# A change to a kernel

A Trainium2 kernel in raw Bass. Each change is traced through the code before it is run; then its result is given, and at the end why.

## The inputs

From the reference program:

~~~python
D_MODEL = 1024
BATCH = 1
SEQ = 512
DEPTH = 1
N_META = 16
M_HEADS = 4
M_HEAD_DIM = D_MODEL // 8
M_WIDTH = M_HEADS * M_HEAD_DIM
M_CHUNK = 64
CONV_WIDTH = 4
A_HEADS = 8
A_HEAD_DIM = D_MODEL // 16
A_WIDTH = A_HEADS * A_HEAD_DIM
KV_RANK = D_MODEL // 8
IDX_HEADS = 4
IDX_DIM = 64
IDX_SCALE = (IDX_HEADS * IDX_DIM) ** -0.5
TOPK_MAX = 256
Q_BLOCK = 128
REL_BUCKETS = 32
REL_MAX_EXACT = 16
REL_MAX_DIST = 128
N_EXPERTS = 16
N_GROUPS = 4
TOPK_EXPERTS = 2
D_EXPERT = D_MODEL // 2
DN_ALPHA = (2 * DEPTH) ** 0.25
DN_BETA = (8 * DEPTH) ** -0.25
IN_SPLITS = (M_WIDTH, M_WIDTH, M_WIDTH, M_WIDTH, M_HEADS, M_HEADS,
             A_WIDTH, KV_RANK, IDX_HEADS * IDX_DIM, IDX_DIM, IDX_HEADS,
             D_MODEL, D_MODEL)
N_IN = sum(IN_SPLITS)
kernel_name = 'hybrid_mlstm_dsa_moe_deepnorm'
_drawn_inputs = setup_inputs
def setup_inputs(seed: int = 0) -> dict:
    key = jax.random.key(seed)
    ks = jax.random.split(key, 26)
    nrm = lambda k, shape, s: jax.random.normal(k, shape, jnp.float32) * s
    gain = lambda k, shape: 1.0 + nrm(k, shape, 0.02)
    L, D, E = DEPTH, D_MODEL, N_EXPERTS
    b_if = jnp.concatenate([nrm(ks[5], (L, M_HEADS), 0.1),
                            jnp.linspace(3.0, 6.0, M_HEADS)[None] + nrm(ks[6], (L, M_HEADS), 0.1)], axis=-1)
    return {
        'x': nrm(ks[0], (BATCH, SEQ, D), 1.0),
        'meta_tokens': nrm(ks[1], (N_META, D), 1.0),
        'ln_in_g': gain(ks[2], (D,)),
        'ln_in_b': nrm(ks[3], (D,), 0.02),
        'w_in': nrm(ks[4], (L, D, N_IN), D ** -0.5),
        'conv_w': nrm(ks[7], (L, CONV_WIDTH, 2 * M_WIDTH), CONV_WIDTH ** -0.5),
        'b_if': b_if,
        'mnorm_g': gain(ks[8], (L, M_WIDTH)),
        'kv_norm_g': gain(ks[9], (L, KV_RANK)),
        'w_uk': nrm(ks[10], (L, A_HEADS, KV_RANK, A_HEAD_DIM), KV_RANK ** -0.5),
        'w_uv': nrm(ks[11], (L, A_HEADS, KV_RANK, A_HEAD_DIM), KV_RANK ** -0.5),
        'w_branch_m': nrm(ks[12], (L, M_WIDTH, D), M_WIDTH ** -0.5),
        'w_branch_a': nrm(ks[13], (L, A_WIDTH, D), A_WIDTH ** -0.5),
        'w_out': nrm(ks[14], (L, D, D), D ** -0.5 * DN_BETA),
        'ln1_g': gain(ks[15], (L, D)),
        'ln1_b': nrm(ks[16], (L, D), 0.02),
        'w_router': nrm(ks[17], (D, E), D ** -0.5),
        'b_router': nrm(ks[18], (E,), 0.01),
        'w_gate': nrm(ks[19], (L, E, D, D_EXPERT), D ** -0.5),
        'w_up': nrm(ks[20], (L, E, D, D_EXPERT), D ** -0.5),
        'w_down': nrm(ks[21], (L, E, D_EXPERT, D), D_EXPERT ** -0.5 * DN_BETA),
        'ln2_g': gain(ks[22], (L, D)),
        'ln2_b': nrm(ks[23], (L, D), 0.02),
        'rel_bias': nrm(ks[24], (REL_BUCKETS, A_HEADS), 0.2),
    }
def setup_inputs(seed=0):
    import zlib
    import numpy as np
    out = dict(_drawn_inputs(seed))
    spreads = {}
    factors = {'mnorm_g': 4.464, 'kv_norm_g': 4.53, 'ln2_g': 2.823, 'ln2_b': 2.909}
    for name, (base, spread) in spreads.items():
        noise = np.random.default_rng([zlib.crc32(name.encode()), seed]).standard_normal(out[name].shape)
        drawn = base * np.exp(spread * noise) if base else spread * noise
        out[name] = jnp.asarray(drawn.astype(out[name].dtype))
    for name, factor in factors.items():
        out[name] = (out[name] * factor).astype(out[name].dtype)
    return out
~~~

## The kernel

This version passes the check below. Parts that the changes do not touch are left out, as marked.

~~~python
import math
from contextlib import ExitStack
import numpy as np
import concourse.bass as bass
from concourse import mybir
F32 = mybir.dt.float32
F32R = mybir.dt.float32r
F16 = mybir.dt.float16
BF16 = mybir.dt.bfloat16
I32 = mybir.dt.int32
U32 = mybir.dt.uint32
ALU = mybir.AluOpType
ACT = mybir.ActivationFunctionType
AX = mybir.AxisListType
P = 128
D = 1024
KC = D // P
S = 512
TT = S // P
META = 16
T = META + S
MH = 4
MW = MH * P
CONV = 4
AH, AD = 8, 64
R = 128
# ... lines 27 to 46 left out
STRIP = T
HALF = T // 2
# ... lines 49 to 64 left out
def build(nc, a, onehot, router_const, entries, no_token, slot_numbers, out, h_dram, table_dram, h1_dram, list_dram, y_dram):
    w_in = a["w_in"][0].rearrange("(c p) n -> p c n", p=P)
    with ExitStack() as ctx:
        base = 16640
        def at(name, shape, dtype, kb):
            return nc.alloc_sbuf_tensor_at(name, shape, dtype, offset=base + int(kb * 1024))
        def sem(name):
            return ctx.enter_context(nc.semaphore(name))
# ... lines 73 to 76 left out
        def little(name, shape, dtype=F32):
            nonlocal small_at
            n = int(np.prod(shape[1:])) * (2 if dtype in (BF16, F16) else 4)
            t = at(name, shape, dtype, small_at)
            small_at += -(-n // 32) * 32 / 1024
            assert small_at <= 62, small_at
            return t
        ident = little("ident", [P, P])
# ... lines 85 to 105 left out
        rsum = little("rsum", [P, AH])
# ... lines 107 to 111 left out
        hscl = little("hscl", [P, TT * MH])
        total2 = little("total2", [P, TT])
        negmu2 = little("negmu2", [P, TT])
        spread2 = little("spread2", [P, TT])
        var2 = little("var2", [P, TT])
        relb = little("relb", [BUCKETS, AH])
        tri_rank = little("tri_rank", [P, P], BF16)
        ones_b = little("ones_b", [P, P], BF16)
        mv1 = little("mv1", [P, TT, 2])
        rstd1 = little("rstd1", [P, TT])
        brout = little("brout", [P, NE])
        rconst = little("rconst", [P, 2 * NE + GROUPS])
# ... lines 124 to 133 left out
        A0 = 62.0
        hT_hi = at("hT_hi", [P, KC, T], F32R, A0)
        hT_lo = at("hT_lo", [P, KC, T], F32R, A0 + 16.5)
        kT = at("kT", [P, MH, T], F32, A0 + 34)
# ... lines 138 to 152 stand in the diff
        cacc = at("cacc", [P, 2, T], F32, A0 + 106.25)
        dw = at("dw", [P, 2, (TT * (TT + 1) // 2) * P + S], F32, A0 + 94)
        md = at("md", [P, S], F32, A0 + 108)
        qidxT = at("qidxT", [P, IH // 2, S], F32, A0 + 110.5)
        kidx2 = at("kidx2", [P, T], F32, A0 + 114.5)
        score = at("score", [P, S], F32, A0 + 116.5625)
        smallT = at("smallT", [P, T], F32, A0 + 118.625)
        c_tok = at("c_tok", [P, TT + 1, R], F32, A0 + 120.75)
        cT = at("cT", [P, T], F32, A0 + 123.25)
# ... lines 162 to 176 stand in the diff
        gates = [at(f"gate{i}", [P, S], F32, A0 + (69.5 + 2 * i if i < 12 else 108 + 2 * (i - 12))) for i in range(2 * KC)]
        hm_hi = at("hm_hi", [P, MH, S], F32R, A0 + 34)
        hm_lo = at("hm_lo", [P, MH, S], F32R, A0 + 42)
# ... lines 180 to 215 left out
        low = [ctx.enter_context(nc.psum_tensor(f"low{i}", [P, 1024], F32)) for i in range(2)]
        bank = [low[0][:, 0:512], low[0][:, 512:1024], low[1][:, 0:512], low[1][:, 512:1024]]
        wide = [ctx.enter_context(nc.psum_tensor(f"wide{i}", [P, 1024], F32)) for i in range(2)]
        bank += [wide[0][:, 0:512], wide[0][:, 512:1024], wide[1][:, 0:512], wide[1][:, 512:1024]]
        names = """
            const_done vec_step act_step pool_step zero_done
            table_in wuk_loaded table_done table_out strips_loaded
            load_consts load_late
            var_ready rstd_ready xn_ready xt_done hi_x lo_x affine_m xm_ready shift_ready h_ready h_stored
            hi_ready lo_ready
            block_done block_out kv_done kv_out
# ... lines 227 to 236 stand in the diff
            late_consts z_added var1_ready rstd1_ready h1t_done h1t_used h1t_out h1_ready h1_stored gained
            router_done scores_ready chosen_ready  dest_ready  listed lists_loaded lists_ready
            m_hi_ready m_lo_ready m_used xe_done xe_hi_ready xe_lo_ready gate_ready hid_ready hd_done
# ... lines 240 to 256 left out
        U_GATE = len(units)
        GATE_ORDER = [6, 7, 0, 1, 2, 3, 4, 5]
# ... lines 259 to 261 left out
        for half in range(2):
            for name in ("w_branch_m", "w_branch_a"):
                w = a[name][0].rearrange("(k p) n -> p k n", p=P)
                units.append([(w[:, :, half * 512:half * 512 + 512], 0, 512)])
        U_OUT = len(units)
        w_out = a["w_out"][0].rearrange("(k p) n -> p k n", p=P)
        for half in range(2):
            for kh in range(2):
                units.append([(w_out[:, kh * 4:kh * 4 + 4, half * 512:half * 512 + 512], 0, 512)])
# ... lines 271 to 283 stand in the diff
            if u == 0:
                return q["kv_done"], 1
            if u < U_GATE:
                return q["block_done"], B_QI + 2 * u
            if u < U_BR:
                return q["block_done"], gate_block(u - U_GATE) + 2
# ... lines 290 to 292 left out
        def expert_unit(e, part):
            if part < 4:
                w = a["w_gate" if part < 2 else "w_up"][0]
                half = w[bass.ds(e, 1), (part % 2) * (D // 2):(part % 2 + 1) * (D // 2), :]
                return half.rearrange("o (k p) n -> p (o k) n", p=P)
            half = a["w_down"][0][bass.ds(e, 1), :, (part % 2) * (D // 2):(part % 2 + 1) * (D // 2)]
# ... lines 299 to 301 left out
        def both_halves(t):
            return t.rearrange("p (x y) -> p x y", x=2)[:, :, 0:HALF]
        def in_halves(t):
            return t.rearrange("p (x y) -> p x y", x=2)
        def logits_at(m):
            qb = m // AH
            if qb < TT - 1:
                return bank[4 + m % 4][:, 0:META + P * (qb + 1)]
            return wide[m % 2][:, 512 - META:512 + S]
        block = ctx.enter_context(nc.Block())
        @block.sync
        def _(sp):
# ... lines 314 to 341 left out
            for u in range(RAW + 1, U_GATE):
                load(u)
                if u == 4:
# ... lines 345 to 350 stand in the diff
            for stored in table_stored:
                sp.wait_ge(stored, 16 * AH // 2)
            for h in range(AH):
# ... lines 354 to 360 stand in the diff
                    sp.wait_ge(q["heads_lo"], 2 * MH)
                    for i in range(TT):
                        sp.dma_start(h1[:, i, :], h_dram[i * P:(i + 1) * P, :]).then_inc(q["h_loaded"], 16)
# ... lines 364 to 414 left out
        def _(pool):
            step = Chain(pool, q["pool_step"])
            nc.gpsimd.memset(raw[:, 0, :], 0.0).then_inc(q["zero_done"], 1)
            pool.wait_ge(q["zero_done"], 1)
            step(nc.gpsimd.memset(mhalf[:, :], -0.5))
            step(nc.gpsimd.memset(css[:, :], 1.0))
            step(nc.gpsimd.memset(ones_b[:, :], 1.0))
            step(nc.gpsimd.memset(tri_rank[:, :], 1.0))
            step(nc.gpsimd.affine_select(out=tri_rank[:, :], in_=tri_rank[:, :], compare_op=ALU.is_ge, fill=0.0,
                                         base=-1, pattern=[[1, P]], channel_multiplier=-1))
            step(nc.gpsimd.memset(ident[:, :], 0.0))
            step(nc.gpsimd.affine_select(out=ident[:, :], in_=ident[:, :], compare_op=ALU.not_equal, fill=1.0,
                                         base=0, pattern=[[-1, P]], channel_multiplier=1))
            nc.gpsimd.tensor_copy(ident_b[:, :], ident[:, :]).then_inc(q["const_done"], 1)
# ... lines 429 to 437 left out
            step(nc.gpsimd.affine_select(out=tri_qs[:, :], in_=tri_qs[:, :], compare_op=ALU.is_ge, fill=NOT_CAUSAL,
                                         base=0, pattern=[[-1, P]], channel_multiplier=1))
            step(nc.gpsimd.memset(tri_st[:, :], 0.0))
            step(nc.gpsimd.affine_select(out=tri_st[:, :], in_=tri_st[:, :], compare_op=ALU.is_ge, fill=NEG_MASK,
                                         base=0, pattern=[[1, P]], channel_multiplier=-1))
            step(nc.gpsimd.memset(mask[:, 0:P], 0.0))
            step(nc.gpsimd.affine_select(out=mask[:, 0:P], in_=mask[:, 0:P], compare_op=ALU.is_ge, fill=NEG_MASK,
                                         base=0, pattern=[[-1, P]], channel_multiplier=1))
# ... lines 446 to 459 left out
            for stored in table_stored:
                pool.wait_ge(stored, 16 * AH // 2)
# ... lines 462 to 542 left out
        def _(act):
            step = Chain(act, q["act_step"])
            def split_hi(u):
# ... lines 546 to 548 left out
                nc.scalar.activation(w_hi[:, u % SPL, :], raw[:, u % RAW, :], ACT.Copy).then_inc(q["hi_ready"], 1)
            def tables_out(h0):
                for h in (h0, h0 + 1):
# ... lines 552 to 554 left out
                    nc.scalar.activation(ftab[:, h % 4, :], wide[h % 2][:, 0:FX], ACT.Copy).then_inc(q["table_out"], 1)
# ... lines 556 to 560 left out
            for i in range(TT):
                act.wait_ge(q["shift_ready"], i + 1)
                nc.scalar.activation(xn[:, i, :], xn[:, i, :], ACT.Identity, bias=shift0[:, i:i + 1], scale=rstd[:, i:i + 1]).then_inc(q["xn_ready"], 1)
            split_hi(0)
            act.wait_ge(q["load_consts"], 16 * 2)
            for c in range(KC):
                act.wait_ge(q["xt_done"], c + 1)
                if c % 2:
                    nc.scalar.activation(hT_hi[:, c, META:T], bank[4 + c % 4][:, :], ACT.Identity,
                                         bias=lnb[:, c:c + 1], scale=lng[:, c:c + 1]).then_inc(q["hi_x"], 1)
# ... lines 571 to 575 left out
                nc.scalar.activation(hT_hi[:, c, META:T], tmpT[:, c % 2, :], ACT.Copy).then_inc(q["hi_x"], 1)
            act.wait_ge(q["affine_m"], 1)
            nc.scalar.activation(hT_hi[:, :, 0:META], tmpM[:, :, :], ACT.Copy).then_inc(q["hi_x"], 1)
            split_hi(1)
            tables_store(0)
            act.wait_ge(q["block_done"], B_SMALL + 1)
            step(nc.scalar.activation(kidx2[0:64, :].rearrange("p (x y) -> p x y", x=2), both_halves(low[0][0:64, :]), ACT.Copy))
            step(nc.scalar.activation(kidx2[64:128, :].rearrange("p (x y) -> p x y", x=2), both_halves(low[0][0:64, :]), ACT.Copy))
            nc.scalar.activation(smallT[64:128, :].rearrange("p (x y) -> p x y", x=2), both_halves(low[0][64:128, :]), ACT.Copy).then_inc(q["block_out"], 1)
            act.wait_ge(q["block_out"], 1)
            act.wait_ge(q["kv_done"], 1)
            nc.scalar.activation(in_halves(cT[:, :]), both_halves(low[1][:, :]), ACT.Copy).then_inc(q["kv_out"], 1)
# ... lines 588 to 604 left out
            def evac(b, dst, func=ACT.Copy):
                act.wait_ge(q["block_done"], b + 1)
                src = bank[b % 2][:, :]
                if len(dst.shape) == 3:
                    src = bank[b % 2][:, 0:dst.shape[1] * dst.shape[2]].rearrange("p (x y) -> p x y", x=dst.shape[1])
                elif len(dst.shape) == 4:
                    src = src.rearrange("p (x y z) -> p x y z", x=dst.shape[1], y=dst.shape[2])
                nc.scalar.activation(dst, src, func).then_inc(q["block_out"], 1)
# ... lines 613 to 627 left out
            def conv_in(i):
                b = B_KM + i
                if i >= 2:
                    act.wait_ge(q["conv_done"], i - 1)
                else:
                    act.wait_ge(q["const_done"], 3)
                act.wait_ge(q["block_done"], b + 1)
                nc.scalar.activation(in_halves(pre[:, i % 2, CONV - 1:]), both_halves(wide[i % 2][:, :]), ACT.Copy).then_inc(q["block_out"], 1)
            def silu(i):
                act.wait_ge(q["conv_done"], i + 1)
                dst = (kT if i < MH else qT)[:, i % MH, :]
                nc.scalar.activation(dst, cacc[:, i % 2, :], ACT.Silu).then_inc(q["silu_done"], 1)
            evac(B_QA, qaT[:, 0, :])
            evac(B_QA + 1, qaT[:, 1, :])
            index_relu(0)
            split_hi(4)
            evac(B_QA + 2, qaT[:, 2, :])
            evac(B_QA + 3, qaT[:, 3, :])
            index_relu(1)
            split_hi(5)
# ... lines 648 to 670 stand in the diff
            act.wait_ge(q["const_done"], 3)
            for n in range(2):
                for t2 in range(2):
                    evac(B_V + 2 * n + t2, v_ext[:, 2 * t2:2 * t2 + 2, 2 * n:2 * n + 2, 0:P])
# ... lines 675 to 678 left out
            nc.scalar.activation(v_ext[0:META, TT, :, 0:P], bank[3][0:META, :].rearrange("p (x y) -> p x y", x=MH), ACT.Copy).then_inc(q["vm_ready"], 1)
            act.wait_ge(q["m_ready"], 1)
            nc.scalar.activation(rows[64:68, 0, :], rows[64:68, 0, :], ACT.Exp, scale=-1.0).then_inc(q["em_ready"], 1)
            for i in range(MH):
# ... lines 683 to 691 stand in the diff
                    if h == 0:
                        act.wait_ge(q["ut_ready"], 1)
                    if h >= 2:
                        act.wait_ge(q["block_done"], B_NUM + 2 * (h - 1))
# ... lines 696 to 702 left out
                if h == 0:
                    evac(B_EARLY, gates[2 * GATE_ORDER[0] + 1][:, :], ACT.Sigmoid)
                if h:
                    for t2 in range(2):
                        b = B_NUM + 2 * (h - 1) + t2
                        evac(b, num[:, 2 * t2:2 * t2 + 2, h - 1, :])
            def gate_out(n):
# ... lines 710 to 716 stand in the diff
                for i in range(4):
                    h = 4 * (n % 2) + i
                    act.wait_ge(q["l_ready"], 4 * n + i + 1)
                    nc.scalar.activation(prob[:, h, 0:w], prob[:, h, 0:w], ACT.Exp, scale=-1.0, bias=nmax[:, h:h + 1],
                                         accum_out=psums[:, h:h + 1]).then_inc(q["e_ready"], 1)
            exps(0)
            for n in range(2 * TT):
# ... lines 724 to 730 stand in the diff
                    exps(n + 1)
                if n < 2:
                    split_hi(U_GATE + n + 2)
            for i in range(MH):
                act.wait_ge(q["hm_ready"], MH)
                nc.scalar.activation(hm_hi[:, i, :], oT[:, i, :], ACT.Copy).then_inc(q["heads_hi"], 1)
            for i in range(MH):
                act.wait_ge(q["ha_ready"], 2 * TT)
                nc.scalar.activation(ha_hi[:, i, :], h_aT[:, i, :], ACT.Copy).then_inc(q["heads_hi"], 1)
# ... lines 740 to 742 left out
            for half in range(2):
                for i in range(4):
                    c = 4 * half + i
                    act.wait_ge(q["y_ready"], c + 1)
                    nc.scalar.activation(yT_hi[:, c, :], yf[:, c % 2, :], ACT.Copy).then_inc(q["y_hi"], 1)
# ... lines 748 to 752 left out
            def m_split_hi(n, j=0):
# ... lines 754 to 760 left out
                nc.scalar.activation(m_hi[n % MS][:, :], (m_spare if is_last(n, j) else m_raw[slot])[:, :], ACT.Copy).then_inc(q["m_hi_ready"], 1)
# ... lines 762 to 764 left out
            def turned_out(i):
# ... lines 766 to 768 left out
                nc.scalar.activation(h1T[:, i % 2, :], wide[i % 2][:, :], ACT.Copy).then_inc(q["h1t_out"], 1)
# ... lines 770 to 781 left out
            nc.scalar.activation(tmp_r[0][:, :, :], bank[0][:, 0:TT * NE].rearrange("p (i x) -> p i x", i=TT), ACT.Sigmoid).then_inc(q["scores_ready"], 1)
            m_split_hi(MS - 1)
            def xe_hi_out(e):
                act.wait_ge(q["xe_done"], e + 1)
                nc.scalar.activation(xe_hi[:, :, :], wide[1][:, :].rearrange("p (c x) -> p c x", c=KC), ACT.Copy).then_inc(q["xe_hi_ready"], 1)
# ... lines 787 to 789 left out
            def hd_hi_out(e):
                act.wait_ge(q["hd_done"], e + 1)
                nc.scalar.activation(hd_hi[:, :, :], bank[3][:, :].rearrange("p (c x) -> p c x", c=F // P), ACT.Copy).then_inc(q["hd_hi_ready"], 1)
            def result_out(slot, used, stored):
                act.wait_ge(q["m_used"], used)
                act.wait_ge(q["ye_free"], stored)
                nc.scalar.activation(ye[slot][:, :], wide[0][:, :], ACT.Copy).then_inc(q["y_out"], 1)
# ... lines 797 to 823 left out
            for half in range(2):
                act.wait_ge(q["m_used"], MU * NE - 1 + half)
                nc.scalar.activation(ye[1][:, half * 512:half * 512 + 512], bank[4 + half][:, :], ACT.Copy).then_inc(q["y_out"], 1)
# ... lines 827 to 849 left out
        def _(pe):
            def take(b):
                pe.wait_ge(q["block_out"], max(b - 1, 1))
                return bank[b % 2]
# ... lines 854 to 862 left out
            def by_channel(outp, u, m, lo, hi):
                wh, wl = has(u)
                for k in range(KC):
                    mm = product(outp, (wh[:, k, m:m + P], wl[:, k, m:m + P]),
                                 (hT_hi[:, k, lo:hi], hT_lo[:, k, lo:hi]), k == 0, k == KC - 1)
                return mm
            def all_tokens(pair, u, m):
                wh, wl = has(u)
                for k in range(KC):
                    for half in range(2):
                        lo = half * HALF
# ... lines 874 to 910 left out
            all_tokens(low[0], 0, 0).then_inc(q["block_done"], 1)
            all_tokens(low[1], 0, R).then_inc(q["kv_done"], 1)
            def channel_unit(u, b):
                for m in range(2):
                    by_channel(take(b + m)[:, :], u, m * P, META, T).then_inc(q["block_done"], 1)
            def conv_unit(u, c):
                for m in range(2):
                    if c == 0 and m == 0:
                        pe.wait_ge(q["relu_ready"], 2 * IH)
                    pe.wait_ge(q["block_out"], B_KM + c + m - 1)
                    all_tokens(wide[(c + m) % 2], u, m * P).then_inc(q["block_done"], 1)
            def index_scores(n):
                if n:
                    pe.wait_ge(q["relu_ready"], 4 * n)
                for i in range(IH):
                    lo = (i % 2) * 64
# ... lines 927 to 930 left out
            by_channel(take(B_QI)[:, :], 1, 0, META, T).then_inc(q["block_done"], 1)
# ... lines 932 to 936 left out
            by_channel(take(B_QI + 1)[:, :], 1, P, META, T).then_inc(q["block_done"], 1)
# ... lines 938 to 943 left out
            channel_unit(2, B_QA)
            pe.wait_ge(q["table_out"], AH)
            pe.wait_ge(q["block_out"], B_QI + 2)
            index_scores(0)
            channel_unit(3, B_QA + 2)
            index_scores(1)
            pe.wait_ge(q["widx_ready"], 1)
            for i in range(TT):
# ... lines 952 to 966 stand in the diff
                    o = take(B_V + 2 * n + t2)
                    for t in range(2):
                        lo = META + (2 * t2 + t) * P
                        mm = by_token(o[:, t * 256:(t + 1) * 256], 8 + n, 0, 256, lo, lo + P)
                    mm.then_inc(q["block_done"], 1)
                    if n == 0 and t2 == 1:
                        pe.wait_ge(q["block_out"], B_V)
                        index_scores(2)
            channel_unit(10, B_O)
            channel_unit(11, B_O + 2)
            pe.wait_ge(q["em_ready"], 1)
            for i in range(TT + 1):
                n, lo = (P, META + (i - 1) * P) if i else (META, 0)
                nc.tensor.transpose(bank[2][0:n, 320 + 4 * i:324 + 4 * i], rows[64:68, 1, lo:lo + n], ident[64:68, 64:68])
# ... lines 981 to 990 stand in the diff
                if h < MH:
                    if h:
                        pe.wait_ge(q["d_ready"], h)
                        pe.wait_ge(q["w_ready"], h)
                    nc.tensor.matmul(bank[3][:, :], sel_row[64:68, h, :], rows[64:68, 2, META:T], start=True, stop=True).then_inc(q["negm_done"], 1)
                    nc.tensor.matmul(bank[4][0:META, :], kT[:, h, 0:META], qT[:, h, META:T], start=True, stop=True)
                    for j in range(TT):
                        o = bank[5][:, :] if j == 0 else bank[6][:, 0:384] if j == 1 else bank[7][:, 0:256] if j == 2 else bank[7][:, 256:384]
                        mm = nc.tensor.matmul(o, kT[:, h, META + j * P:META + (j + 1) * P], qT[:, h, META + j * P:T], start=True, stop=True)
                    mm.then_inc(q["st_done"], 1)
                if h == 0:
                    by_channel(take(B_EARLY)[:, :], U_GATE, P, META, T).then_inc(q["block_done"], 1)
                if h:
                    g = h - 1
                    pe.wait_ge(q["w_ready"], h)
                    for i in range(TT):
                        if i % 2 == 0:
                            o = take(B_NUM + 2 * g + i // 2)
                        oo = o[:, (i % 2) * (P + 1):(i % 2 + 1) * (P + 1)]
                        nc.tensor.matmul(oo, dw[0:META, g % 2, DOFF[TT] + i * P:DOFF[TT] + (i + 1) * P], v_ext[0:META, TT, g, :], start=True, stop=False)
                        for j in range(i + 1):
                            lo = DOFF[j] + (i - j) * P
# ... lines 1013 to 1070 stand in the diff
                    mm.then_inc(q["block_done"], 1)
# ... lines 1072 to 1083 stand in the diff
            pe.wait_ge(q["block_out"], B_END)
            for half in range(2):
                for br in range(2):
                    u = U_BR + 2 * half + br
# ... lines 1088 to 1090 left out
                    for i in range(4):
                        if half and br == 0:
# ... lines 1093 to 1241 left out
        def _(dve):
# ... lines 1243 to 1308 left out
            def index_sum(n):
                qb, w = n + 1, P * (n + 2)
# ... lines 1311 to 1332 left out
            def conv(i):
                cb = (i + MH) % (2 * MH)
                dve.wait_ge(q["block_out"], B_KM + i + 1)
                if i >= 2:
                    dve.wait_ge(q["silu_done"], i - 1)
# ... lines 1338 to 1344 left out
                ins.then_inc(q["conv_done"], 1)
# ... lines 1346 to 1382 left out
            for h in range(MH):
# ... lines 1384 to 1391 left out
                scale = float(P ** -0.5)
# ... lines 1393 to 1396 left out
                v.scalar_tensor_tensor(out=wm, in0=bank[4][0:META, :], scalar=scale, in1=wm, op0=ALU.mult, op1=ALU.mult).then_inc(q["w_ready"], 1)
            dve.wait_ge(q["block_out"], B_NUM + 2 * MH)
# ... lines 1399 to 1411 left out
            dve.wait_ge(q["block_done"], B_NUM + 2 * MH)
# ... lines 1413 to 1422 left out
            def biased(n):
                qb = n // 2
                w = META + P * (qb + 1)
                for i in range(4):
                    h = 4 * (n % 2) + i
                    dve.wait_ge(q["logits_done"], 4 * n + i + 1)
                    if n >= 2 and i == 0:
                        dve.wait_ge(q["block_done"], B_PT + 4 * (n - 1))
                    v.tensor_tensor_reduce(out=prob[:, h, 0:w], in0=logits_at(4 * n + i)[:, 0:w],
                                           in1=strips[:, h, STRIP - w:STRIP], scale=-1.0, scalar=3.0e38, op0=ALU.add, op1=ALU.min,
# ... lines 1433 to 1439 stand in the diff
                w = META + P * (n // 2 + 1)
# ... lines 1441 to 1449 stand in the diff
                if n + 1 < 2 * TT:
                    biased(n + 1)
                if n:
# ... lines 1453 to 1460 stand in the diff
            for i in range(MH):
                dve.wait_ge(q["heads_hi"], i + 1)
# ... lines 1463 to 1470 left out
            for half in range(2):
                for i in range(4):
# ... lines 1473 to 1476 left out
                    v.tensor_tensor(ytmp[:, i, :], bank[4 + i][:, :], gates[c][:, :], ALU.mult).then_inc(q["bm_ready"], 1)
# ... lines 1478 to 1497 left out
            def add_part(half, i, part_at):
                dve.wait_ge(q["z_part"], part_at)
                part = h1[:, i, half * 512:(half + 1) * 512]
                v.scalar_tensor_tensor(out=part, in0=part, scalar=ALPHA, in1=bank[i if half else 4 + i][:, :], op0=ALU.mult, op1=ALU.add).then_inc(q["z_added"], 1)
                dve.wait_ge(q["z_added"], 4 * half + i + 1)
# ... lines 1503 to 1525 left out
            pair = pairs[:, :, :]
# ... lines 1527 to 1565 left out
            def lists_out(e0, e1):
                n = e1 - e0
                dve.wait_ge(q["router_done"], 2 + e1)
                pair = bank[2][:, 2 * e0:2 * e1].rearrange("p (e x) -> p e x", x=2)
# ... lines 1570 to 1693 left out
~~~

## The check

Each version is built for the chip and then run in the instruction-level simulator with its race detector on. The run must end, and the outputs must be finite and agree with the reference within bounds. A version can fail by a data race, a semaphore race, a deadlock, NaN or inf, wrong values, a read of memory that it has not written, or a refusal by the build. The simulator fills memory that was never written with NaN and refuses most reads of bytes that still belong to an earlier tile.

## Change 1, to the kernel above

~~~diff
--- before.py
+++ after.py
@@ -138,15 +138,15 @@
         qT = at("qT", [P, MH, T], F32, A0 + 42.5)
         v_ext = at("v_ext", [P, TT + 1, MH, P + 1], F32, A0 + 51)
         oT = at("oT", [P, MH, S], F32, A0 + 61.5)
-        q_lat = at("q_lat", [P, AH, S], F32, A0 + 69.5)
+        khT = at("khT", [P, AH // 2, T], F32, A0 + 69.5)
         gbc = at("gbc", [P, D], F32, A0 + 69.5)
         bbc = at("bbc", [P, D], F32, A0 + 73.5)
         xm = at("xm", [META, D], F32, A0 + 77.5)
         tmpT = at("tmpT", [P, 2, S], F32, A0 + 81.5)
-        wuk = at("wuk", [P, AH, AD], F32, A0 + 81.5)
+        wuk = at("wuk", [P, AH, AD], F32, A0 + 136.5)
         kvg = at("kvg", [P, R], F32, A0 + 139)
-        qaT = at("qaT", [P, AH // 2, S], F32, A0 + 85.5)
-        num = at("num", [P, TT, MH, P + 1], F32, A0 + 85.5)
+        qaT = at("qaT", [P, AH // 2, S], F32, A0 + 77.75)
+        num = at("num", [P, TT, MH, P + 1], F32, A0 + 85.75)
         xn = at("xn", [P, TT, D], F32, A0 + 94)
         relu = at("relu", [P, IH, S], F32, A0 + 94)
         pre = at("pre", [P, 2, CONV - 1 + T], F32, A0 + 102)
@@ -162,15 +162,16 @@
         mask = at("mask", [P, (TT * (TT + 1) // 2) * P], BF16, A0 + 125.5)
         rows = at("rows", [P, 3, T], F32, A0 + 128)
         sel_row = at("sel_row", [P, MH, P], F32, A0 + 134.25)
-        wukT = at("wukT", [P, AH // 2, P], F32, A0 + 136.5)
         tmpM = at("tmpM", [P, KC, META], F32, A0 + 138.5)
         strips = at("strips", [P, AH, STRIP], F32, A0 + 34)
         hn = at("hn", [P, TT, MW], F32, A0 + 94)
         pT = at("pT", [P, TT, AH // 2, P], F32, A0 + 51)
-        pTm = at("pTm", [META, AH // 2, P], F32, A0 + 59)
-        prob = at("prob", [P, AH, STRIP], F32, A0 + 85.5)
-        o_lat = at("o_lat", [P, AH // 2, P], F32, A0 + 102.5)
-        wuv = at("wuv", [P, AH, AD], F32, A0 + 118.5)
+        pTm = at("pTm", [P, P], F32, A0 + 59)
+        prob = at("prob", [P, AH, STRIP], F32, A0 + 85.75)
+        wuv = at("wuv", [P, AH, AD], F32, A0 + 142.25)
+        v_h = at("v_h", [P, TT, AH * AD], F32, A0 + 128)
+        v_m = at("v_m", [P, 2, AD], F32, A0 + 136)
+        pm = at("pm", [P, 2, P], F32, A0 + 59.5)
         h_aT = at("h_aT", [P, AH // 2, S], F32, A0 + 136.5)
         ftab = at("ftab", [P, 4, FX], F32, A0 + 51)
         oneh = at("oneh", [BUCKETS, FX], F32, A0 + 139.5)
@@ -227,10 +228,10 @@
              fabs_ready ckv_done css_ready cvar_ready crs_ready c_ready ct_done ct_ready
             wt_done widx_ready idx_done relu_ready relu_used mask_ready
             m_ready em_ready ut_done ut_ready
-             silu_done conv_done wukt_done wukt_ready
+             silu_done conv_done kh_done kh_out vh_done vh_out
             negm_done st_done md_ready d_ready w_ready
             hvar_ready hrs_ready hn_ready hnt_done hm_ready
-            logits_done l_ready e_ready p_ready  ptm_done ptm_ready pv_done olat_ready uv_done ha_ready
+            logits_done l_ready e_ready p_ready  pm_ready ptm_done ptm_ready pv_done ha_ready
             heads_hi heads_lo
             bm_done ba_done bm_ready y_ready y_hi y_lo
             z_part h_loaded  vm_ready
@@ -271,13 +272,14 @@
         NU = len(units)
         def unit3(t, slot, u):
             return t[:, slot, :].rearrange("p (c n) -> p c n", c=KC if u < U_BR else 4)
-        B_SMALL, B_QI, B_QA, B_KM, B_QM, B_V, B_O, B_QLAT = 0, 1, 3, 7, 11, 15, 19, 23
-        B_EARLY = B_QLAT + AH
+        B_SMALL, B_QI, B_QA, B_KM, B_QM, B_V, B_O, B_EARLY = 0, 1, 3, 7, 11, 15, 19, 23
         B_NUM = B_EARLY + 1
-        B_PT = B_NUM + 2 * MH + 3
+        B_VH = B_NUM + 2 * MH
+        B_GATE = B_VH + TT + 1
+        B_PT = B_GATE + 3
         B_END = B_PT + TT * AH + 12
         def gate_block(n):
-            return B_NUM + 2 * MH + 2 * n - 1 if n < 2 else B_PT + TT * AH + 2 * (n - 2)
+            return B_GATE + 2 * n - 1 if n < 2 else B_PT + TT * AH + 2 * (n - 2)
         DOFF = [0, 512, 896, 1152, 1280]
         MOFF = [0, P, 3 * P, 6 * P]
         def last_use(u):
@@ -345,6 +347,7 @@
                     sp.wait_ge(q["hi_x"], KC + 1)
                     sp.wait_ge(q["lo_x"], KC + 1)
                     sp.dma_start(wuk[:, :, :], a["w_uk"][0].rearrange("h r d -> r h d")).then_inc(q["wuk_loaded"], 16)
+                    sp.dma_start(wuv[:, :, :], a["w_uv"][0].rearrange("h r d -> r h d")).then_inc(q["wuk_loaded"], 16)
             for u in range(U_GATE, U_GATE + 2):
                 load(u)
             sp.wait_ge(q["st_done"], MH)
@@ -354,7 +357,6 @@
                 src = bass.AP(tensor=table_dram.tensor, offset=table_dram.offset + h * P * FX + P - 1,
                               ap=[[FX - 1, P], [1, STRIP]])
                 sp.dma_start(strips[:, h, :], src).then_inc(q["strips_loaded"], 16)
-            sp.dma_start(wuv[:, :, :], a["w_uv"][0].rearrange("h r d -> r h d")).then_inc(q["strips_loaded"], 16)
             for u in range(U_GATE + 2, NU):
                 load(u)
                 if u == U_BR + 2:
@@ -648,23 +650,28 @@
             act.wait_ge(q["ct_done"], 1)
             step(nc.scalar.activation(cT[:, META:T], bank[3][:, :], ACT.Copy))
             nc.scalar.activation(cT[:, 0:META], bank[2][:, 288:288 + META], ACT.Copy).then_inc(q["ct_ready"], 1)
-            act.wait_ge(q["wukt_done"], 1)
-            nc.scalar.activation(wukT[:, :, :], bank[3][:, :].rearrange("p (x y) -> p x y", x=AH // 2), ACT.Copy).then_inc(q["wukt_ready"], 1)
+            def keys_out(p2):
+                act.wait_ge(q["kh_done"], p2 + 1)
+                nc.scalar.activation(in_halves(khT[:, p2, :]), both_halves(low[1][:, :]), ACT.Copy, scale=AD ** -0.5).then_inc(q["kh_out"], 1)
             conv_in(0)
             conv_in(1)
+            keys_out(0)
             split_hi(6)
             conv_in(2)
             conv_in(3)
+            keys_out(1)
             split_hi(7)
             silu(0)
             silu(1)
             conv_in(4)
             conv_in(5)
+            keys_out(2)
             split_hi(8)
             silu(2)
             silu(3)
             conv_in(6)
             conv_in(7)
+            keys_out(3)
             split_hi(9)
             silu(4)
             silu(5)
@@ -683,9 +690,6 @@
                 evac(B_O + i, oT[:, i, :], ACT.Sigmoid)
                 if i % 2:
                     split_hi(U_GATE + i // 2)
-            for h in range(AH):
-                act.wait_ge(q["block_done"], B_QLAT + h + 1)
-                nc.scalar.activation(q_lat[:, h, :], bank[(B_QLAT + h) % 2][:, :], ACT.Copy, scale=AD ** -0.5).then_inc(q["block_out"], 1)
             for h in range(MH + 1):
                 if h < MH:
                     act.wait_ge(q["md_ready"], h + 1)
@@ -710,7 +714,11 @@
                 b = gate_block(n)
                 evac(b, gates[2 * GATE_ORDER[n]][:, :], ACT.Sigmoid)
                 evac(b + 1, gates[2 * GATE_ORDER[n] + 1][:, :], ACT.Sigmoid)
-            evac(B_NUM + 2 * MH, gates[2 * GATE_ORDER[0]][:, :], ACT.Sigmoid)
+            for i in range(TT):
+                evac(B_VH + i, v_h[:, i, :])
+            act.wait_ge(q["block_done"], B_VH + TT + 1)
+            nc.scalar.activation(v_m[:, :, :], bank[(B_VH + TT) % 2][:, 0:2 * AD].rearrange("p (x y) -> p x y", x=2), ACT.Copy).then_inc(q["block_out"], 1)
+            evac(B_GATE, gates[2 * GATE_ORDER[0]][:, :], ACT.Sigmoid)
             gate_out(1)
             def exps(n):
                 w = META + P * (n // 2 + 1)
@@ -724,7 +732,7 @@
                 act.wait_ge(q["ptm_done"], n + 1)
                 if n:
                     act.wait_ge(q["pv_done"], n)
-                nc.scalar.activation(pTm[:, :, :], bank[2][0:META, :].rearrange("p (x y) -> p x y", x=4), ACT.Copy).then_inc(q["ptm_ready"], 1)
+                nc.scalar.activation(pTm[:, :], bank[2][:, 0:P], ACT.Copy).then_inc(q["ptm_ready"], 1)
                 for i in range(4):
                     evac(B_PT + 4 * n + i, pT[:, 0:n // 2 + 1, i, :])
                 if n + 1 < 2 * TT:
@@ -952,15 +960,24 @@
                 nc.tensor.transpose(bank[3][:, i * P:(i + 1) * P], c_tok[:, i, :], ident[:, :])
             nc.tensor.transpose(bank[2][:, 288:288 + META], c_tok[0:META, TT, :], ident[0:META, 0:META]).then_inc(q["ct_done"], 1)
             conv_unit(4, 0)
-            pe.wait_ge(q["wuk_loaded"], 16)
-            pe.wait_ge(q["ct_ready"], 1)
-            for p2 in range(AH // 2):
-                mm = nc.tensor.transpose(bank[3][:, p2 * P:(p2 + 1) * P], wuk[:, 2 * p2:2 * p2 + 2, :].rearrange("p a b -> p (a b)"), ident[:, :])
-            mm.then_inc(q["wukt_done"], 1)
+            def keys(p2):
+                if p2 == 0:
+                    pe.wait_ge(q["wuk_loaded"], 32)
+                    pe.wait_ge(q["ct_ready"], 1)
+                else:
+                    pe.wait_ge(q["kh_out"], p2)
+                for half in range(2):
+                    mm = nc.tensor.matmul(bank[2 + half][:, 0:HALF], wuk[:, 2 * p2:2 * p2 + 2, :].rearrange("p a b -> p (a b)"),
+                                          cT[:, half * HALF:(half + 1) * HALF], start=True, stop=True)
+                mm.then_inc(q["kh_done"], 1)
+            keys(0)
             conv_unit(5, 2)
+            keys(1)
             conv_unit(6, 4)
+            keys(2)
             conv_unit(7, 6)
-            pe.wait_ge(q["wukt_ready"], 1)
+            keys(3)
+            pe.wait_ge(q["kh_out"], AH // 2)
             for n in range(2):
                 by_token(bank[3][:, 256 * n:256 * (n + 1)], 8 + n, 0, 256, 0, P)
                 for t2 in range(2):
@@ -981,10 +998,6 @@
             for i in range(TT):
                 mm = nc.tensor.transpose(bank[2][:, 340 + 4 * i:344 + 4 * i], rows[64:68, 0, META + i * P:META + (i + 1) * P], ident[64:68, 64:68])
             mm.then_inc(q["ut_done"], 1)
-            for h in range(AH):
-                lo = (h % 2) * 64
-                nc.tensor.matmul(take(B_QLAT + h)[:, :], wukT[lo:lo + 64, h // 2, :], qaT[lo:lo + 64, h // 2, :],
-                                 start=True, stop=True).then_inc(q["block_done"], 1)
             pe.wait_ge(q["vm_ready"], 1)
             pe.wait_ge(q["silu_done"], 2 * MH)
             for h in range(MH + 1):
@@ -1013,58 +1026,61 @@
                             mm = nc.tensor.matmul(oo, dw[:, g % 2, lo:lo + P], v_ext[:, j, g, :], start=False, stop=(j == i))
                         if i % 2:
                             mm.then_inc(q["block_done"], 1)
-            by_channel(take(B_NUM + 2 * MH)[:, :], U_GATE, 0, META, T).then_inc(q["block_done"], 1)
+            for i in range(TT):
+                nc.tensor.matmul(take(B_VH + i)[:, :], cT[:, META + i * P:META + (i + 1) * P], wuv[:, :, :].rearrange("p a b -> p (a b)"),
+                                 start=True, stop=True).then_inc(q["block_done"], 1)
+            o = take(B_VH + TT)
+            for h in range(AH):
+                lo = 32 * (h % 4)
+                mm = nc.tensor.matmul(o[lo:lo + 32, (h // 4) * AD:(h // 4 + 1) * AD], cT[:, 0:32], wuv[:, h, :], start=True, stop=True)
+            mm.then_inc(q["block_done"], 1)
+            by_channel(take(B_GATE)[:, :], U_GATE, 0, META, T).then_inc(q["block_done"], 1)
             channel_unit(U_GATE + 1, gate_block(1))
             for h in range(MH):
                 pe.wait_ge(q["hn_ready"], TT * MH)
                 for i in range(TT):
                     mm = nc.tensor.transpose(bank[4 + h][:, i * P:(i + 1) * P], hn[:, i, h * P:(h + 1) * P], ident[:, :])
                 mm.then_inc(q["hnt_done"], 1)
-            def logits(n):
+            def logits(n, pl):
                 qb = n // 2
                 nr = P * (qb + 1)
-                for i in range(4):
-                    h = 4 * (n % 2) + i
+                heads = (2 * pl, 2 * pl + 1)
+                for i in heads:
                     m = 4 * n + i
                     if m >= (TT - 1) * AH:
                         pe.wait_ge(q["l_ready"], m - 1)
                     elif m >= 4:
                         pe.wait_ge(q["l_ready"], m - 3)
-                    o = logits_at(m)
-                    qs = q_lat[:, h, qb * P:(qb + 1) * P]
-                    if qb < TT - 1:
-                        nc.tensor.matmul(o, qs, cT[:, 0:META + nr], start=True, stop=False)
-                    else:
-                        nc.tensor.matmul(o[:, 0:META], qs, cT[:, 0:META], start=True, stop=True)
-                        nc.tensor.matmul(o[:, META:META + nr], qs, cT[:, META:META + nr], start=True, stop=False)
+                pair = 2 * (n % 2) + pl
+                lows = [(i, 64 * (i % 2), logits_at(4 * n + i)) for i in heads]
+                if qb < TT - 1:
+                    for i, lo, o in lows:
+                        nc.tensor.matmul(o, qaT[lo:lo + 64, pair, qb * P:(qb + 1) * P], khT[lo:lo + 64, pair, 0:META + nr], start=True, stop=False)
+                else:
+                    for i, lo, o in lows:
+                        nc.tensor.matmul(o[:, 0:META], qaT[lo:lo + 64, pair, qb * P:(qb + 1) * P], khT[lo:lo + 64, pair, 0:META], start=True, stop=True)
+                    for i, lo, o in lows:
+                        nc.tensor.matmul(o[:, META:META + nr], qaT[lo:lo + 64, pair, qb * P:(qb + 1) * P], khT[lo:lo + 64, pair, META:META + nr], start=True, stop=False)
+                for i, lo, o in lows:
                     nc.tensor.matmul(o[:, META:META + nr], ident_b[:, :], mask[:, MOFF[qb]:MOFF[qb] + nr], start=False, stop=True).then_inc(q["logits_done"], 1)
-            def from_latent(n):
-                pe.wait_ge(q["olat_ready"], n + 1)
-                for i in range(4):
-                    h = 4 * (n % 2) + i
-                    lo = (i % 2) * 64
-                    mm = nc.tensor.matmul(bank[3][lo:lo + 64, (i // 2) * P:(i // 2 + 1) * P], wuv[:, h, :], o_lat[:, i, :], start=True, stop=True)
-                mm.then_inc(q["uv_done"], 1)
             pe.wait_ge(q["hm_ready"], MH)
             pe.wait_ge(q["mask_ready"], TT - 1)
-            pe.wait_ge(q["block_out"], B_QLAT + AH)
-            logits(0)
-            pe.wait_ge(q["strips_loaded"], 16 * (AH + 1))
+            logits(0, 0)
+            logits(0, 1)
+            pe.wait_ge(q["block_out"], B_GATE)
             for n in range(2 * TT):
                 qb = n // 2
                 if n + 1 < 2 * TT:
-                    logits(n + 1)
+                    logits(n + 1, 0)
                 if n:
                     pe.wait_ge(q["ptm_ready"], n)
+                pe.wait_ge(q["pm_ready"], n + 1)
+                nc.tensor.transpose(bank[2][:, 0:P], pm[:, n % 2, :], ident[:, :]).then_inc(q["ptm_done"], 1)
+                if n + 1 < 2 * TT:
+                    logits(n + 1, 1)
                 for i in range(4):
                     h = 4 * (n % 2) + i
                     pe.wait_ge(q["p_ready"], 4 * n + i + 1)
-                    mm = nc.tensor.transpose(bank[2][0:META, i * P:(i + 1) * P], prob[:, h, 0:META], ident[:, :])
-                mm.then_inc(q["ptm_done"], 1)
-                if n:
-                    from_latent(n - 1)
-                for i in range(4):
-                    h = 4 * (n % 2) + i
                     o = take(B_PT + 4 * n + i)
                     for j in range(qb + 1):
                         mm = nc.tensor.transpose(o[:, j * P:(j + 1) * P], prob[:, h, META + j * P:META + (j + 1) * P], ident[:, :])
@@ -1072,12 +1088,16 @@
                 if n:
                     pe.wait_ge(q["ha_ready"], n)
                 pe.wait_ge(q["ptm_ready"], n + 1)
-                nc.tensor.matmul(bank[3][:, :], c_tok[0:META, TT, :], pTm[:, :, :], start=True, stop=False)
-                pe.wait_ge(q["block_out"], B_PT + 4 * n + 4)
-                for j in range(qb + 1):
-                    mm = nc.tensor.matmul(bank[3][:, :], c_tok[:, j, :], pT[:, j, :, :], start=False, stop=(j == qb))
+                place = lambda i: bank[3][64 * (i % 2):64 * (i % 2) + 64, (i // 2) * P:(i // 2 + 1) * P]
+                for i in range(4):
+                    nc.tensor.matmul(place(i), v_m[32 * i:32 * i + META, n % 2, :], pTm[32 * i:32 * i + META, :], start=True, stop=False)
+                for pl in range(2):
+                    pe.wait_ge(q["block_out"], B_PT + 4 * n + 2 * pl + 2)
+                    for j in range(qb + 1):
+                        for i in (2 * pl, 2 * pl + 1):
+                            h = 4 * (n % 2) + i
+                            mm = nc.tensor.matmul(place(i), v_h[:, j, h * AD:(h + 1) * AD], pT[:, j, i, :], start=False, stop=(j == qb))
                 mm.then_inc(q["pv_done"], 1)
-            from_latent(2 * TT - 1)
             for g in range(2, 8):
                 channel_unit(U_GATE + g, gate_block(g))
             pe.wait_ge(q["ha_ready"], 2 * TT)
@@ -1433,7 +1453,7 @@
                                            accum_out=nmax[:, h:h + 1]).then_inc(q["l_ready"], 1)
             def heads_out(n):
                 qb = n // 2
-                dve.wait_ge(q["uv_done"], n + 1)
+                dve.wait_ge(q["pv_done"], n + 1)
                 v.tensor_copy(h_aT[:, 2 * (n % 2):2 * (n % 2) + 2, qb * P:(qb + 1) * P],
                               bank[3][:, 0:2 * P].rearrange("p (i x) -> p i x", i=2)).then_inc(q["ha_ready"], 1)
             def weights(n):
@@ -1441,9 +1461,12 @@
                 lo = 4 * (n % 2)
                 dve.wait_ge(q["e_ready"], 4 * n + 4)
                 step(v.reciprocal(rsum[:, lo:lo + 4], psums[:, lo:lo + 4]))
+                v.tensor_tensor(pm[:, n % 2, :].rearrange("p (i x) -> p i x", i=4), prob[:, lo:lo + 4, 0:32],
+                                rsum[:, lo:lo + 4].rearrange("p (i o) -> p i o", o=1).to_broadcast([P, 4, 32]), ALU.mult).then_inc(q["pm_ready"], 1)
+                dve.wait_ge(q["pm_ready"], n + 1)
                 for i in range(4):
-                    v.tensor_scalar(prob[:, lo + i, 0:w], prob[:, lo + i, 0:w], rsum[:, lo + i:lo + i + 1], None, ALU.mult).then_inc(q["p_ready"], 1)
-            dve.wait_ge(q["strips_loaded"], 16 * (AH + 1))
+                    v.tensor_scalar(prob[:, lo + i, META:w], prob[:, lo + i, META:w], rsum[:, lo + i:lo + i + 1], None, ALU.mult).then_inc(q["p_ready"], 1)
+            dve.wait_ge(q["strips_loaded"], 16 * AH)
             biased(0)
             weights(0)
             for n in range(2 * TT):
@@ -1453,8 +1476,6 @@
                     heads_out(n - 1)
                 if n + 1 < 2 * TT:
                     weights(n + 1)
-                dve.wait_ge(q["pv_done"], n + 1)
-                v.tensor_copy(o_lat[:, :, :], bank[3][:, :].rearrange("p (i x) -> p i x", i=4)).then_inc(q["olat_ready"], 1)
                 if n < 2:
                     split_lo(U_GATE + n + 2)
             heads_out(2 * TT - 1)
~~~

### Trace

1. The hunks, in order.
- Layout: q_lat becomes khT [P,4,T] at 69.5; wuk moves to 136.5, qaT to 77.75, num and prob to 85.75, wuv to 142.25. wukT and o_lat go. pTm becomes [P,P]; v_h (128), v_m (136) and pm (59.5) are new.
- Semaphores: kh_done, kh_out, vh_done, vh_out and pm_ready come; wukt_*, olat_ready and uv_done go.
- Block numbers: B_QLAT goes, B_VH and B_GATE come.
- SP: the wuv DMA moves beside wuk, on wuk_loaded.
- ACT: keys_out reads low[1]; the q_lat evacuation goes; v_h and v_m evacuations come; pTm copies bank[2][:, 0:P].
- PE: keys() uses banks 2 and 3; value blocks come; logits are issued by pairs; one pm transpose replaces four; the PV product goes straight to bank 3.
- DVE: heads_out waits on pv_done; weights writes pm; the o_lat copy goes.

2. SBUF layout, in KiB from A0. khT is 4*528*4 = 8448 B, so 69.5 to 77.75. qaT spans 77.75 to 85.75. num is 8256 B, ending at 93.8125, below dw at 94. prob is 16896 B, ending at 102.25, and its heads 0 to 3 end at exactly 94.0, so `biased(0)` does not touch hn. v_h spans 128 to 136, v_m 136 to 136.5, wuk 136.5 to 138.5, wuv 142.25 to 144.25. The end stays below h_aT's 144.5, which existed before.

3. Does khT overwrite gbc or bbc while they are live? `keys_out(0)` follows `conv_in(0)` and `conv_in(1)` on ACT. Those write pre (102 to 106.15), which lies on xn tokens 2 and 3. The consumers of gbc are in left-out lines, and nothing printed contradicts the order. qaT over xm and tmpT: block B_QA needs hT_lo, whose inputs were tmpT, so that reuse is ordered by data.

4. Do v_h and v_m overwrite rows or sel_row early? Their last printed readers are the `negm_done` matmuls for h=3. The evacuation waits for block_done past B_VH, later on PE, where matmuls complete in program order (the Trainium skill's TensorE page). pm at 59.5 lies on v_ext; DVE waits `block_done, B_NUM + 2 * MH` first, after the last v_ext read. h_aT over wuv: heads_out waits pv_done, later than the wuv matmuls. These close.

5. Block counts. O is 19 to 22, B_EARLY=23, B_NUM=24, B_VH=32 to 36, B_GATE=37, gate_block(1)=38 and 39, B_PT=40, B_END=84. gate_block(0)+2=38 is the count after block 37. ACT evacuates 32 to 35, then 36, 37, 38, 39 in the same order. `take(40)` waits for 39. `pe.wait_ge(q["block_out"], B_GATE)` means blocks 0 to 36 are out, so v_h and v_m are written before use. The counts agree.

6. keys(): wuk_loaded reaches 32 only when both DMAs have fully landed. keys(0) waits ct_ready, so banks 2 and 3 are evacuated of cT. keys(1), (2), (3) wait kh_out 1, 2, 3, and bank 3 is reused for the V meta block after kh_out 4. Output row a*64+d is head 2*p2+a, which matches `khT[lo:lo+64, pair]` with pair = 2*(n%2)+pl. The scale is applied once, to the keys. No cycle: keys_out(p2) needs only keys(p2), issued before the next conv unit.

7. logits(n, pl). For m=24: l_ready 23; for m=25: 24, covering m=22 and 23 in banks 6 and 7. For m=26: 25; m=27: 26, and DVE can reach 26 because logits_done 25 and 26 come from logits(6,0). The two row tiles (0 and 64) of a pair write different banks: 4+m%4, or wide[0] against wide[1]. Each bank holds one open group. biased(6) needs block_done 60, reached in PE trip 4. DVE computes weights(n) before biased(n+1), so pm_ready n+1 needs nothing later on PE. This closes.

8. v_m: head h goes to partitions 32*(h%4), columns (h//4)*64. h=0 and h=4 share a bank and quadrant with start=True, but each group is one matmul with start and stop, and clearing bits leaves data. v_m row 32i+t is head 4x+i, meta token t. pm columns 32i+x transpose to the same rows. w is at least 144, so prob[0:32] is written. Operand starts 0, 32, 64 and 96 are legal row tiles. The values are correct up to here.

9. The PV product for n=0, in issue order, with `place(i)` = bank[3][64*(i%2) : +64, (i//2)*128 : +128]:
- i=0: partitions 0-63, columns 0-127, start=True, stop=False.
- i=1: partitions 64-127, columns 0-127, start=True.
- i=2: partitions 0-63, columns 128-255, start=True.
- i=3: partitions 64-127, columns 128-255, start=True.
Do the disjoint columns keep the groups apart? The Trainium skill's PSUM page says no: a `first_mm` matmul clears the written bits of the whole 2 KiB bank on every quadrant it writes. i=2 therefore clears the bits of i=0's columns in quadrants 0 and 1, and i=3 clears those of i=1 in quadrants 2 and 3. All four groups are still open.

10. The continuation is `nc.tensor.matmul(place(i), v_h[:, j, ...], pT[:, j, i, :], start=False, stop=(j == qb))`. For j=0, i=0 the bits of columns 0-127 are clear, so the matmul overwrites the meta partial sum instead of adding. i=1 does the same. For i=2 and i=3 the bits are still set, so they accumulate correctly. In the middle trip n=4 (qb=2), j=0 overwrites again for i=0 and 1, and j=1, 2 add onto the reduced sum. In the last trip n=7 the same happens with heads 4 and 5. Heads 0, 1, 4 and 5 lose all 16 meta tokens in every query block.

11. Was this hazard present in the removed code? There one start=True matmul covered all of bank[3][:, :], and from_latent's four matmuls were complete groups with nothing to accumulate. Neither depended on surviving bits. Size of the loss: query 0 attends to 16 meta keys and itself, so nearly all its attention output vanishes in four of eight heads. Later blocks lose a smaller share, but w_branch_a, the router and the output carry the change. The results stay finite.

12. A second hazard lies in the same lines. i=0 (row tile 0) and i=2 (row tile 64) write the same bank and quadrants from different row tiles, with only i=1 between them. i=1 and i=3 (rows 32 and 96) do likewise. The PSUM page says such concurrent writes can raise a collision on hardware. Whether they overlap depends on timing, and PE program order serves them in sequence, so this is possible rather than certain.

13. Remaining places. pTm waits pv_done n before it is rewritten. The bank 2 transpose waits ptm_ready n. The bank 3 write waits ha_ready n. The pm double slot is safe, because weights(n+1) follows heads_out(n-1), whose pv_done n comes after transpose n-1. DVE's strips wait of 16*AH matches the eight strip DMAs.

14. Weighing: the lost meta sums follow from the bit rule on every schedule, give finite numbers and, by the PSUM page, raise no error on a chip. The row-tile collision in the same four matmuls ranks second, as possible only. No deadlock or unwritten read was found in the printed lines. The forecast is wrong values in the attention heads that share a bank and quadrant with a later group's start.

Verdict before the run: it gives wrong values (chance of passing: 7 in 100).

### Result

The version failed with a data race.

~~~text
PsumBankConflict: PSUM bank conflict (core 0): PE WRITE(low1) and the earlier PE WRITE(low1) both use PSUM bank 3, partitions 0-31, and nothing orders them: the earlier instruction is PE instruction #1285 and engine PE is only synchronized with PE instructions through #1282. PSUM collision: two Tensor Engine matmuls from different row tiles (stationary operands at SBUF partitions 0 and 64, tiling mode 32x64) write the same PSUM bank quadrant (partitions 0-63 and 0-63) without ordering. The PE array runs different row tiles of one tiling mode concurrently; on trn2 this is NRT error 1004 (PSUM_COLLISION) at 4 or more fp32 columns per matmul and silently wrong sums at 1-2 columns.
Prior Instruction I-3228 :  PE Matmult wait:S[ptm_ready]>=1 out=[dt.float32@low1_set+512:[[1024, 64], [1, 128]]] in=[dt.float32@pTm_136_set:[[128, 16], [1, 128]], dt.float32@v_m_140_set:[[128, 16], [1, 64]]] start_tensor_calc=True stop_tensor_calc=False tile_size=(32, 64) tile_position=(0, 0) 
Current Instruction I-3230 :  PE Matmult out=[dt.float32@low1_set+640:[[1024, 64], [1, 128]]] in=[dt.float32@pTm_136_set+8192:[[128, 16], [1, 128]], dt.float32@v_m_140_set+8192:[[128, 16], [1, 64]]] start_tensor_calc=True stop_tensor_calc=False tile_size=(32, 64) tile_position=(64, 0) 
~~~

## Trying a fix

Step 12: the message's row tiles 0 and 64, I-3228 and I-3230, are meta matmuls `i=0` and `i=2` in bank 3. The repair tried here orders the second pair after the first, and is also to cure steps 9 and 10: one bit-clearing start per quadrant pair.

~~~diff
--- before.py
+++ after.py
@@ -1091,5 +1091,9 @@
                 place = lambda i: bank[3][64 * (i % 2):64 * (i % 2) + 64, (i // 2) * P:(i // 2 + 1) * P]
                 for i in range(4):
-                    nc.tensor.matmul(place(i), v_m[32 * i:32 * i + META, n % 2, :], pTm[32 * i:32 * i + META, :], start=True, stop=False)
+                    if i == 2:
+                        pe.wait_ge(q["vh_done"], n + 1)
+                    mm = nc.tensor.matmul(place(i), v_m[32 * i:32 * i + META, n % 2, :], pTm[32 * i:32 * i + META, :], start=(i < 2), stop=False)
+                    if i == 1:
+                        mm.then_inc(q["vh_done"], 1)
                 for pl in range(2):
                     pe.wait_ge(q["block_out"], B_PT + 4 * n + 2 * pl + 2)
~~~

The unused `vh_done` rises once per trip at `i=1`; PE waits for it before `i=2`, needing no other engine. Starts at `i=0` and `i=1` clear both halves of bank 3, so `i=2` and `i=3` overwrite clear columns and every later product adds. The switch to full-row matmuls resembles the logits' switch, which ran. The main risk is a late tile in left-out lines over `v_h` or `v_m`. Chance of passing: 77 in 100.

The patched version stopped with an error in the simulator.

~~~text
RuntimeError: I-3237: start=False matmul into low1 outside an open accumulation group in that PSUM bank (none started, already stopped, or the data belongs to another group): missing start=True?
~~~

### A second try, on top of the first

The collision is gone and the meta matmuls run, but the first patch fell short: it joined the columns of heads `i` and `i + 2` into one accumulation group and left the stops as they were. With each wait counted as one instruction, I-3237 is nine after I-3228 and falls on the `v_h` matmul of `i=2` in trip 0. There `qb` is 0, so the `v_h` matmuls of `i=0` and `i=1` carried `stop=True` at `j=0` and closed the groups of both halves of bank 3. The `start=False` matmul of `i=2` then finds its group already stopped. In later trips the line `stop=(j == qb)` would do the same after `pl=0`. A repair has to stop each shared group only at its last matmul, the one of `i=2` or `i=3` with `j == qb`.

~~~diff
--- before.py
+++ after.py
@@ -1101,5 +1101,5 @@
                         for i in (2 * pl, 2 * pl + 1):
                             h = 4 * (n % 2) + i
-                            mm = nc.tensor.matmul(place(i), v_h[:, j, h * AD:(h + 1) * AD], pT[:, j, i, :], start=False, stop=(j == qb))
+                            mm = nc.tensor.matmul(place(i), v_h[:, j, h * AD:(h + 1) * AD], pT[:, j, i, :], start=False, stop=(pl == 1 and j == qb))
                 mm.then_inc(q["pv_done"], 1)
             for g in range(2, 8):
~~~

Each half of bank 3 now holds one group: started by `i=0` or `i=1`, continued by every product of both heads, stopped by `i=2` or `i=3` at `j == qb`. The last of these carries `pv_done`, so `heads_out` reads after both stops. The remaining risks are a stop that is credited only to the columns it writes, and a later tile in left-out lines over the new layout. Chance of passing: 77 in 100.

The patched version passed the check.

The run confirms the wait, the shared starts and the late stop together; neither the starts nor the wait was tested alone, and the patched version was not run on a chip. The patch cures the collision and, by the bit rule, the lost meta sums. It gives up the overlap between the first and second pair of meta matmuls. By the PSUM page a stop changes nothing on hardware, so the late stop serves the simulator's group check.

## Why change 1 failed

The rule is in the message and on the Trainium skill's PSUM page: different row tiles must not write one bank and quadrant at once, and disjoint columns do not help. Before the change a single `c_tok[0:META, TT, :]` product, starting at partition 0, wrote the whole of `bank[3]` for four heads.

The second run gave a rule of the simulator's group check: under it a `start=False` matmul needs an open accumulation group, and a stop closes the group for every head that shares it.

A chip would be harmed by the collision: both page and message give error 1004 at 4 or more fp32 columns, and here there are 128.

The trace in hindsight. Step 12 found the very pair but wrote "PE program order serves them in sequence, so this is possible rather than certain". That was assumed. The Trainium skill's TensorE page has matmuls in different row tiles run concurrently, with starts about 4 ns apart; completing in order does not separate their writes. The conflict stood in the first trip, before any result could be compared, so step 14's ranking was wrong.

Steps 9 and 10 hold by the PSUM page's bit rule. The failing run stopped before showing the lost sums, and no run showed them. The patched version lacks that fault as well: the second pair no longer starts a group, so it clears no bits.

To carry over. When a change slices a matmul's contraction operands at partitions 32*i, list row tile, bank and quadrants for each matmul. Treat two different row tiles of one tiling mode on one bank and quadrant, with neither a wait that covers the earlier one's completion nor an explicit drain between them, as a conflict, whatever the columns and the issue order. Where heads then share one accumulation group, start it at its first matmul and stop it at its last.
